# A change to a kernel

A Trainium2 kernel in Tile for eight cores. Each change is traced through the code before it is run; then its result is given, and at the end why.

## The inputs

From the reference program:

~~~python
D_MODEL = 1024
BATCH = 1
SEQ = 1024
DEPTH = 1
GRID_W = 64
CTX_LEN = 256
RET_HEADS = 8
RET_DK = 64
RET_DV = 64
RET_W = RET_HEADS * RET_DK
RET_VW = RET_HEADS * RET_DV
RET_CHUNK = 128
NA_HEADS = 8
NA_DH = 64
NA_W = NA_HEADS * NA_DH
NA_WIN_H = 8
NA_WIN_W = 16
D_FF = 4 * D_MODEL
ROPE_BASE = 10000.0
EPS = 1e-6
NEG_INF = -1e30
IN_COLS = 2 * RET_W + 2 * RET_VW + 3 * NA_W + 2 * D_MODEL
SPLIT_AT = (RET_W, 2 * RET_W, 2 * RET_W + RET_VW, 2 * RET_W + 2 * RET_VW,
            2 * RET_W + 2 * RET_VW + NA_W, 2 * RET_W + 2 * RET_VW + 2 * NA_W,
            2 * RET_W + 2 * RET_VW + 3 * NA_W)
kernel_name = 'hybrid_retention_natten_dit_block'
_drawn_inputs = setup_float32
def setup_float32(seed: int = 0) -> dict:
    key = jax.random.key(0)
    ks = jax.random.split(key, 18)
    def nrm(k, shape, s):
        return jax.random.normal(k, shape, jnp.float32) * s
    base_logit = jnp.asarray(np.log(2.0 ** (5 + np.arange(RET_HEADS)) - 1.0), jnp.float32)
    return {
        'x': nrm(ks[0], (BATCH, SEQ, D_MODEL), 1.0),
        'c': nrm(ks[1], (BATCH, D_MODEL), 1.0),
        'ctx': nrm(ks[2], (BATCH, CTX_LEN, D_MODEL), 1.0),
        'c_ctx': nrm(ks[3], (D_MODEL,), 1.0),
        'w_ada': nrm(ks[4], (DEPTH, D_MODEL, 6 * D_MODEL), 0.5 * D_MODEL ** -0.5),
        'b_ada': nrm(ks[5], (DEPTH, 6 * D_MODEL), 0.02),
        'norm_pre_mix': 1.0 + nrm(ks[6], (DEPTH, D_MODEL), 0.02),
        'norm_post_mix': 1.0 + nrm(ks[7], (DEPTH, D_MODEL), 0.02),
        'norm_pre_ffn': 1.0 + nrm(ks[8], (DEPTH, D_MODEL), 0.02),
        'norm_post_ffn': 1.0 + nrm(ks[9], (DEPTH, D_MODEL), 0.02),
        'w_in': nrm(ks[10], (DEPTH, D_MODEL, IN_COLS), D_MODEL ** -0.5),
        'ret_decay_logit': base_logit[None, None, :] + nrm(ks[11], (DEPTH, 2, RET_HEADS), 0.05),
        'w_ret_out': nrm(ks[12], (DEPTH, RET_VW, D_MODEL), RET_VW ** -0.5),
        'na_rpb': nrm(ks[13], (DEPTH, NA_HEADS, 2 * NA_WIN_H - 1, 2 * NA_WIN_W - 1), 0.02),
        'w_na_out': nrm(ks[14], (DEPTH, NA_W, D_MODEL), NA_W ** -0.5),
        'w_o': nrm(ks[15], (DEPTH, D_MODEL, D_MODEL), D_MODEL ** -0.5),
        'w_ff1': nrm(ks[16], (DEPTH, D_MODEL, D_FF), D_MODEL ** -0.5),
        'w_ff2': nrm(ks[17], (DEPTH, D_FF, D_MODEL), D_FF ** -0.5),
    }
def setup_float32(seed=0):
    import zlib
    import numpy as np
    out = dict(_drawn_inputs(seed))
    spreads = {}
    factors = {'norm_pre_mix': 4.958,
     'norm_post_mix': 22.74,
     'norm_pre_ffn': 30.889,
     'norm_post_ffn': 32.518,
     'na_rpb': 30.199}
    for name, (base, spread) in spreads.items():
        noise = np.random.default_rng([zlib.crc32(name.encode()), seed]).standard_normal(out[name].shape)
        drawn = base * np.exp(spread * noise) if base else spread * noise
        out[name] = __import__('jax').numpy.asarray(drawn.astype(out[name].dtype))
    for name, factor in factors.items():
        out[name] = (out[name] * factor).astype(out[name].dtype)
    return out
def setup_inputs():
    return {k: jnp.asarray(v).astype(jnp.bfloat16) for k, v in setup_float32(0).items()}
~~~

## The kernel

This version passes the check below. Parts that the changes do not touch are left out, as marked.

~~~python
import numpy as np
import ml_dtypes
import concourse.bass as bass
from concourse import mybir
from concourse.libnrt import PhysicalAddress, get_dma_mask_from_physical, logical_to_physical_core_id
BF = mybir.dt.bfloat16
F32 = mybir.dt.float32
ACTF = mybir.ActivationFunctionType
ALU = mybir.AluOpType
AX = mybir.AxisListType
GROUPS = [list(range(8))]
P = 128
BIG = 1e30
OFF = {
    "rbs": 51200,
    "xoT": 81920,
    "za": 141312,
    "ycat": 57856,
    "D": 49152,
    "every": 0,
    "w1_0": 0,
    "w1_1": 8192,
# ... lines 23 to 106 left out
def input_shard_spec():
    c8 = ("core_a", "core_b", "hbm")
    return {
        "na_rpb": (None, c8, None, None),
        "ret_decay_logit": (None, None, c8),
    }
def _tables():
# ... lines 114 to 124 left out
    A = np.maximum(idx[None, :] - idx[:, None], 0).astype(np.float32)
    B = np.maximum(idx[:, None] - idx[None, :], 0).astype(np.float32)
    E = np.where(idx[:, None] < 64, idx[None, :] + 1, P - idx[None, :]).astype(np.float32)
# ... lines 128 to 138 left out
def kernel(tc, ins, outs):
# ... lines 140 to 145 left out
    pad_d = nc.dram_tensor("rpb_pad", [P, 1120], BF)
# ... lines 147 to 153 left out
    def after(dma, inst):
        tc.add_manual_dep(dma.ins, inst.ins.name, sync_dep, reason="pace")
        return dma
# ... lines 157 to 162 left out
    ):
        def T(name, shape, dt):
            return mp.tile(shape, dt, name=name, offset=OFF[name])
        def big():
            return pp.tile([P, 1024], F32, name="big", tag="big")
        def mm():
            return pp.tile([P, 512], F32, name="mm", tag="mm")
        def tp():
            return pp.tile([P, 8, P], BF, name="tp", tag="tp")
        def tpf():
            return pp.tile([P, 512], F32, name="tpf", tag="tp")
        def flat(ap):
            return ap.rearrange("p a b -> p (a b)")
        cb = p.tile([P, cb_np.shape[1]], BF, name="cb")
        cf = p.tile([P, cf_np.shape[1]], F32, name="cf")
        identt = p.tile([P, P], BF, name="ident")
        ident = identt[:]
# ... lines 180 to 184 left out
        ag1 = p.tile([P, 8, 4], F32, name="ag1")
        m2 = p.tile([P, 8, 4], F32, name="m2")
        G = p.tile([P, 8, 256], BF, name="G")
        yT = p.tile([P, 8, P], BF, name="yT")
        cc_cm = tc.collective(replica_groups=GROUPS, shared_outs=[ag1[:], m2[:], G[:], yT[:]], sems=4)
        cc = cc_cm.__enter__()
        def send(i, dst, src, **kw):
            return cc.remote_dma_broadcast_einops(dst, src, remote_sem=cc.sems[i], **kw)
        def recv(i, inc, dst):
            return cc.wait_inc(cc.sems[i], inc, acquire=[dst])
        v1 = T("v1", [16, P], BF)
        v1b = T("v1b", [24, P], BF)
        lg = p.tile([P, 2], BF, name="lg")
        rp = T("rp", [1, 1120], BF)
        ones = p.tile([P, P], BF, name="ones")
        nc.gpsimd.memset(ones[:], 1.0)
        neghalf = p.tile([P, 8], F32, name="neghalf")
# ... lines 202 to 210 left out
        def loadx(i, eng=nc.sync):
            t = T(f"x{i}" if i < 8 else f"c{i - 8}", [P, 1024], BF)
            eng.dma_start(out=t[:], in_=x[i * P:(i + 1) * P, :] if i < 8 else ins["ctx"][0][(i - 8) * P:(i - 7) * P, :])
            xt.append(t)
# ... lines 215 to 220 left out
        def loadw(slot, s):
            return nc.sync.dma_start(out=w7[:, :, slot, :], in_=w_in4[:, :, s, bass.ds(pid * 64, 64)])
# ... lines 223 to 225 left out
        loadw(4, 6)
        def spin(n, w=512):
            d = big()
            for _ in range(n):
                nc.tensor.matmul(d[:, 0:w], lhsT=ones[:], rhs=ones[:].unsqueeze(1).to_broadcast([P, w // P, P]), start=True, stop=True)
        ssx = p.tile([P, 10], F32, name="ssx")
        rsx = p.tile([P, 10], F32, name="rsx")
        xT = T("xT", [P, 8, 1024], BF)
        xcT = T("xcT", [P, 8, 256], BF)
        def xprep(i):
            pt = tp()
            for b in range(8):
                nc.tensor.transpose(pt[:, b, :], xt[i][:, b * P:(b + 1) * P], ident)
            if i == 2:
                nc.scalar.copy(out=xT[:, :, i * P:(i + 1) * P], in_=pt[:])
            elif i < 8:
                nc.vector.tensor_copy(xT[:, :, i * P:(i + 1) * P], pt[:])
            else:
                nc.scalar.copy(out=xcT[:, :, (i - 8) * P:(i - 7) * P], in_=pt[:])
        def stats(i):
            sq = wk.tile([P, 1024], BF, name="sq", tag="sq")
            nc.scalar.activation(out=sq[:], in_=xt[i][:], func=ACTF.Square, scale=1.0 / 32, accum_out=ssx[:, i:i + 1])
            nc.gpsimd.tensor_scalar(out=rsx[:, i:i + 1], in0=ssx[:, i:i + 1], scalar1=1e-6, scalar2=None, op0=ALU.add)
            nc.gpsimd.tensor_tensor(out=rsx[:, i:i + 1], in0=rsx[:, i:i + 1], in1=neghalf[:, 0:1], op=ALU.pow)
        warm = p.tile([P, 1], F32, name="warm")
# ... lines 251 to 255 left out
        vc = p.tile([P, 40], F32, name="vc")
        nc.vector.tensor_copy(vc[:, 0:16], pv[:, 0, 0:16])
        th = p.tile([P, 16], F32, name="th")
        nc.scalar.activation(out=th[:], in_=vc[:, 0:16], func=ACTF.Tanh, scale=0.5)
        nc.vector.tensor_scalar(out=th[:], in0=th[:], scalar1=0.5, scalar2=0.5, op0=ALU.mult, op1=ALU.add)
        sil = p.tile([P, 16], F32, name="sil")
        nc.vector.tensor_tensor(out=sil[:], in0=th[:], in1=vc[:, 0:16], op=ALU.mult)
        sl = p.tile([P, 4, 8], BF, name="sl")
# ... lines 264 to 266 left out
        lf = p.tile([P, 2], F32, name="lf")
        ax = p.tile([P, 2], F32, name="ax")
        u = p.tile([P, 2], F32, name="u")
        nc.scalar.activation(out=ax[:], in_=lg[:], func=ACTF.Abs)
        nc.scalar.activation(out=u[:], in_=ax[:], func=ACTF.Exp, scale=-1.0)
        nc.vector.tensor_scalar(out=u[:], in0=u[:], scalar1=1.0, scalar2=None, op0=ALU.add)
        nc.scalar.activation(out=ax[:], in_=u[:], func=ACTF.Ln)
        nc.vector.tensor_scalar(out=lf[:], in0=lg[:], scalar1=0.0, scalar2=None, op0=ALU.min)
        nc.scalar.activation(out=warm[:], in_=ones[:, 0:1], func=ACTF.Tanh)
        pa = mm()
        for j in range(2):
            for k in range(8):
                nc.tensor.matmul(pa[:, 4 * j:4 * j + 4], lhsT=wada1[:, k, j * P:(j + 1) * P], rhs=sl[:, :, k], start=(k == 0), stop=(k == 7))
        pas = p.tile([P, 8], F32, name="pas")
        nc.vector.tensor_copy(pas[:], pa[:, 0:8])
        pav = pas[:].rearrange("p (j l) -> p j l", l=4)
        am = p.tile([P, 2, 2], F32, name="am")
# ... lines 284 to 290 left out
        nc.sync.dma_start(out=rp[:, 4 * 48 + 16:19 * 48 + 16].rearrange("o (r k) -> o r k", k=48)[:, :, 0:31], in_=ins["na_rpb"][0, 0].unsqueeze(0))
        spin(7)
        xprep(0)
        pv = tp()
        nc.tensor.transpose(pv[:, 0, 0:24], v1b[:], ident[0:24, 0:24])
        nc.vector.tensor_copy(vc[:, 16:40], pv[:, 0, 0:24])
        spin(7)
        for i in range(2):
            stats(i)
        lv = p.tile([P, 1], F32, name="lv")
        ln8 = p.tile([P, 1], F32, name="ln8")
        tmp = wk.tile([P, P], F32, name="mtmp", tag="sw")
        tmp2 = wk.tile([P, P], F32, name="mtmp2", tag="sw")
        dmask = p.tile([P, P], BF, name="dmask")
        qdec = p.tile([P, P], BF, name="qdec")
        g128 = p.tile([P, 1], F32, name="g128")
        kd = p.tile([P, 6], F32, name="kd")
        kde = p.tile([P, 6], F32, name="kde")
# ... lines 309 to 337 left out
        def paced(dma):
            if len(pace) > 1:
                after(dma, pace[-2])
            pace.append(dma)
            return dma
        def loadw1(i):
            w1[i] = T(f"w1_{i}", [P, 8, 512], BF)
            return paced(nc.sync.dma_start(out=w1[i][:], in_=w1v[:, :, i * 512:(i + 1) * 512]))
        def loadw2(n, q):
            w2[n, q] = T(f"w2_{n}{q}", [P, 8, 512], BF)
            return paced(nc.sync.dma_start(out=w2[n, q][:], in_=w2v[:, q * 8:q * 8 + 8, n * 512:(n + 1) * 512]))
        wm = T("wm", [P, 8, 1024], BF)
        paced(nc.sync.dma_start(out=wm[0:64], in_=ins["w_ret_out"][0].rearrange("(h p) f -> p h f", p=64)))
# ... lines 351 to 355 left out
        bb = p.tile([P, 320], BF, name="bb")
        def tokproj(t):
            ps = mm()
            for k in range(8):
                nc.tensor.matmul(ps[:, 0:320], lhsT=xT[:, k, t * P:(t + 1) * P], rhs=flat(wf[:, k, 2:7, :]), start=(k == 0), stop=(k == 7))
            return ps
        def tokevac(t, ps):
            nc.vector.scalar_tensor_tensor(out=flat(tk[:, t]), in0=ps[:, 0:320], scalar=rsx[:, t:t + 1], in1=bb[:], op0=ALU.mult, op1=ALU.add)
        qst = T("qst", [P, 1024], BF)
        kst = T("kst", [P, 1024], BF)
        kcst = p.tile([P, 256], BF, name="kcst")
        sg = p.tile([P, 8, 64], BF, name="sg")
        tg = wk.tile([P, 8, 64], BF, name="tg", tag="gp")
        qk = T("qk", [P, 8, 3, 64], BF)
        kw = T("kw", [P, 8, 2, 64], BF)
        def rope(hf):
            s = slice(hf * 4, hf * 4 + 4)
            sw = wk.tile([P, 4, 2, 64], BF, name="sw", tag="sw")
            for h0, h1 in ((0, 32), (32, 0)):
                nc.vector.tensor_tensor(out=sw[:, :, :, h0:h0 + 32], in0=tk[:, s, 0:4:3, h1:h1 + 32],
                                        in1=sind[:, s, h0:h0 + 32].unsqueeze(2).to_broadcast([P, 4, 2, 32]), op=ALU.mult)
            nc.vector.tensor_tensor(out=qk[:, s, 0:2], in0=tk[:, s, 0:4:3, :], in1=cosd[:, s].unsqueeze(2).to_broadcast([P, 4, 2, 64]), op=ALU.mult)
            nc.vector.tensor_tensor(out=qk[:, s, 0:2], in0=qk[:, s, 0:2], in1=sw[:], op=ALU.add)
            nc.scalar.copy(out=qk[:, s, 2], in_=qk[:, s, 1])
        qkt = {}
        def qkproj(n):
            w = 512 if n < 2 else 256
            ps = mm()
            for k in range(8):
                nc.tensor.matmul(ps[:, 0:w], lhsT=flat((wf if n < 2 else wc)[:, k, 0:2, :]),
                                 rhs=xT[:, k, n * 512:(n + 1) * 512] if n < 2 else xcT[:, k, :], start=(k == 0), stop=(k == 7))
            tt = qkt[n] = wk.tile([P, 512], F32, name="tt", tag="sb")
            nc.vector.tensor_tensor(out=tt[:, 0:w], in0=ps[:, 0:w], in1=rbs[:, n * 512:n * 512 + w], op=ALU.mult)
            kd_ = kst[:, n * 512:(n + 1) * 512] if n < 2 else kcst[:]
            nc.scalar.activation(out=kd_[64:128], in_=tt[64:128, 0:w], func=ACTF.Identity, bias=bt[64:128, n // 2:n // 2 + 1])
            if n < 2:
                s = slice(n * 512, (n + 1) * 512)
                nc.scalar.activation(out=qst[0:64, s].rearrange("p (C r c) -> p r C c", C=4, r=8), in_=tt[0:64, :].rearrange("p (r C c) -> p r C c", C=4, r=8),
                                     func=ACTF.Identity, scale=-0.125, bias=bq[:, 0:1])
                nc.gpsimd.tensor_copy(qst[64:128, s], qst[0:64, s])
        def klow(n):
            w = 512 if n < 2 else 256
            kd_ = kst[:, n * 512:(n + 1) * 512] if n < 2 else kcst[:]
            nc.vector.scalar_tensor_tensor(out=kd_[0:64], in0=qkt[n][64:128, 0:w], scalar=bt[64:128, n // 2:n // 2 + 1], in1=kd_[64:128], op0=ALU.add, op1=ALU.subtract)
        rhl = p.tile([P, 2, 10], BF, name="rhl")
        rsT = p.tile([20, P], BF, name="rsT")
        rbs = T("rbs", [P, 1280], F32)
        def row_rstd():
            nc.vector.tensor_copy(rhl[:, 0, :], rsx[:])
            nc.vector.tensor_tensor(out=rhl[:, 1, :], in0=rsx[:], in1=rhl[:, 0, :], op=ALU.subtract)
        def row_rstd_t():
            prs = tp()
            nc.tensor.transpose(prs[0:20, 0, :], flat(rhl[:]), ident)
            nc.vector.tensor_copy(rsT[:], prs[0:20, 0, :])
        def row_bcast():
            rb = [big(), big()]
            for t in range(10):
                nc.tensor.matmul(rb[t // 8][:, t % 8 * P:(t % 8 + 1) * P], lhsT=sel[:, t, :], rhs=rsT[:], start=True, stop=True)
            nc.scalar.copy(out=rbs[:, 0:1024], in_=rb[0][:])
            nc.scalar.copy(out=rbs[:, 1024:1280], in_=rb[1][:, 0:256])
        m1 = p.tile([P, 2, 16], F32, name="m1")
        amul = p.tile([P, 2, 8], F32, name="amul")
        shb = p.tile([P, 2, 8], BF, name="shb")
# ... lines 419 to 427 left out
        def bias_row(w, l, n):
            ps = mm()
            for k in range(8):
                nc.tensor.matmul(ps[:, 0:n], lhsT=shb[:, l, k:k + 1].to_broadcast([P, P]), rhs=w(k), start=(k == 0), stop=(k == 7))
            return ps
        pb = mm()
        for s_ in (slice(2, 5), slice(5, 7)):
            o = pb[0:2, (s_.start - 2) * 64:(s_.stop - 2) * 64]
            for k in range(8):
                nc.tensor.matmul(o, lhsT=shb[:, :, k], rhs=flat(w7[:, k, s_, :]), start=(k == 0), stop=(k == 7))
        pbs = p.tile([2, 320], BF, name="pbs")
        nc.scalar.copy(out=pbs[:], in_=pb[0:2, 0:320])
# ... lines 440 to 443 left out
        bbc = p.tile([P, 192], BF, name="bbc")
        for l, (o, n) in enumerate(((0, 320), (512, 192))):
            nc.tensor.matmul(pbb[:, o:o + n], lhsT=ident[0:2, l:l + 1].to_broadcast([2, P]), rhs=pbs[:, 0:n], start=True, stop=True)
        nc.scalar.copy(out=bb[:], in_=pbb[:, 0:320])
        gtab = T("gtab", [P, 512], F32)
        def decays():
            nc.gpsimd.tensor_tensor(out=kd[:, 0:2], in0=jr, in1=lf[:], op=ALU.mult)
            nc.gpsimd.tensor_tensor(out=kd[:, 2:6].rearrange("p (a b) -> p a b", b=2), in0=cr.rearrange("p (a b) -> p a b", b=2),
                                    in1=lf[:].unsqueeze(1).to_broadcast([P, 2, 2]), op=ALU.mult)
            nc.gpsimd.tensor_scalar(out=tmp[:], in0=tA, scalar1=lf[:, 0:1], scalar2=None, op0=ALU.mult)
            nc.gpsimd.tensor_scalar(out=tmp2[:], in0=tB, scalar1=lf[:, 1:2], scalar2=None, op0=ALU.mult)
            nc.gpsimd.tensor_tensor(out=tmp[:], in0=tmp[:], in1=tmp2[:], op=ALU.add)
        def decay_exps():
            nc.scalar.activation(out=kde[:], in_=kd[:], func=ACTF.Exp, bias=ln8[:, 0:1])
            nc.scalar.activation(out=dmask[:], in_=tmp[:], func=ACTF.Exp, bias=ln8[:, 0:1])
            nc.scalar.activation(out=qdec[:], in_=tE, func=ACTF.Exp, scale=lv[:, 0:1])
            nc.scalar.activation(out=g128[:], in_=lv[:], func=ACTF.Exp, scale=128.0)
        qfb = T("qfb", [P, 8, P], BF)
        qbb = T("qbb", [P, 8, P], BF)
# ... lines 463 to 475 left out
        def fold_gates(k):
            nc.gpsimd.tensor_tensor(out=wgf[:, k:k + 4, :], in0=wg[:, k:k + 4, :], in1=amul[:, 0, k:k + 4].unsqueeze(2).to_broadcast([P, 4, 256]), op=ALU.mult)
# ... lines 478 to 480 left out
        for v in range(2):
            nb = T(f"nb{v}", [P, 12, 48], BF)
            nc.gpsimd.tensor_tensor(out=nb[:], in0=rm[:, v].unsqueeze(2).to_broadcast([P, 12, 48]), in1=rt[:, 4 - 4 * v:16 - 4 * v, :], op=ALU.subtract)
            nbr.append(nb)
        def bias_table(i):
            v, u = i % 3, 16 - 8 * (i % 3)
            nc.gpsimd.tensor_tensor(out=nbias[i][:, 0:384].rearrange("p (j k) -> p j k", k=32), in0=nbr[i // 3][:, :, u:u + 32],
                                    in1=cm[:, v].unsqueeze(1).to_broadcast([P, 12, 32]), op=ALU.add)
        for i in range(3):
            bias_table(i)
        gv = p.tile([P, 28], F32, name="gv")
        am2 = p.tile([P, 4], F32, name="am2")
        def fold_ctx(k0):
            for k in range(k0, k0 + 4):
                nc.vector.tensor_scalar(out=wc[:, k], in0=w7[:, k, 0:5, :], scalar1=amul[:, 1, k:k + 1], scalar2=None, op0=ALU.mult)
        tokevac(0, tokproj(0))
        for t in range(3, 10):
# ... lines 498 to 502 left out
            if t == 9:
                row_rstd_t()
                pv2 = tp()
                nc.tensor.transpose(pv2[:, 0, 0:28], v2[:], ident[0:28, 0:28])
                nc.vector.tensor_copy(gv[:], pv2[:, 0, 0:28])
            tokevac(t - 2, ps)
# ... lines 509 to 513 left out
        CS = (0, 8, 24, 32)
# ... lines 515 to 517 left out
        xown = p.tile([P, 1024], BF, name="xown")
        xoT = T("xoT", [P, 8, P], BF)
        for c in range(4):
            for q in range(4):
# ... lines 522 to 525 left out
            if c == 2:
                nc.sync.dma_start(out=xown[:], in_=x[bass.ds(pid * P, P), :])
                loadw1(0)
        nc.sync.dma_start(out=xoT[:], in_=xT[:, :, bass.ds(pid * P, P)])
        loadw1(1)
        pbt = mm()
        for k in range(8):
            nc.tensor.matmul(pbt[:, 0:2], lhsT=flat(w7[:, k, 0:2, :]), rhs=shb[:, :, k], start=(k == 0), stop=(k == 7))
        row_bcast()
        fold_ctx(4)
        bt = p.tile([P, 2], F32, name="bt")
        nc.vector.tensor_copy(bt[:], pbt[:, 0:2])
        bq = p.tile([64, 1], F32, name="bq")
# ... lines 539 to 542 left out
        qkproj(0)
        pk = tp()
        for c in range(8):
            nc.tensor.transpose(pk[0:64, c, :], qk[:, c, 0, :], ident)
        bias_table(3)
        bias_table(4)
        qkproj(1)
        klow(0)
        pq = tp()
        for c in range(8):
            nc.tensor.transpose(pq[:, c, :], flat(qk[:, c, 1:3, :]), ident)
        qkproj(2)
        klow(1)
        klow(2)
        nc.scalar.copy(out=kT[:], in_=pk[0:64])
        rsxh = p.tile([P, 8], F32, name="rsxh")
        rinv = p.tile([P, 8], F32, name="rinv")
# ... lines 560 to 564 left out
        def gates(t, ps=None, k1=8):
            k0 = 0
            if ps is None:
                ps = mm()
                nc.tensor.matmul(ps[:, 0:256], lhsT=dgi[:, t, :], rhs=bbg[:], start=True, stop=False)
            else:
                k0 = 6
            for k in range(k0, k1):
                nc.tensor.matmul(ps[:, 0:256], lhsT=xT[:, k, t * P:(t + 1) * P], rhs=wgf[:, k, :], start=False, stop=(k == 7))
            return ps if k1 < 8 else nc.scalar.activation(out=gs[:, t, :], in_=ps[:, 0:256], func=ACTF.Tanh, scale=rsxh[:, t:t + 1])
        nap = {}
        def na_scores(t):
            q_ = qst[:, t * P:(t + 1) * P]
            S = big()
            nc.tensor.matmul(S[:, 0:384], lhsT=q_, rhs=kst[:].rearrange("p (r c) -> p r c", c=64)[:, t // 4 * 4:t // 4 * 4 + 12, CS[t % 4]:CS[t % 4] + 32], start=True, stop=True)
            for h in range(2):
                nc.tensor.matmul(S[:, 384 + h * P:512 + h * P], lhsT=q_, rhs=kcst[:, h * P:(h + 1) * P], start=True, stop=True)
            nap[t] = S
        def na_softmax(t):
            S, w = nap[t], 640
            sb = wk.tile([P, 640], F32, name="sb", tag="sb")
            mn = wk.tile([P, 1], F32, name="mn", tag="mn", bufs=4)
            nc.vector.tensor_tensor_reduce(out=sb[:], in0=S[:, 0:w], in1=nbias[t // 4 * 3 + (0, 1, 1, 2)[t % 4]][:],
                                           scale=1.0, scalar=3e38, op0=ALU.add, op1=ALU.min, accum_out=mn[:])
            pr = wk.tile([P, 640], BF, name="pr", tag="pr")
            sm = wk.tile([P, 1], F32, name="sm", tag="sm", bufs=4)
            nc.scalar.activation(out=pr[:], in_=sb[:], func=ACTF.Exp, scale=-1.0, bias=mn[:, 0:1], accum_out=sm[:])
            nap[t] = (pr, sm)
        def na_transpose(t):
            pr, sm = nap[t]
            pt = tp()
            for j in range(5):
                nc.tensor.transpose(pt[:, j, :], pr[:, j * P:(j + 1) * P], ident)
            prT = wk.tile([P, 5, P], BF, name="prT", tag="prT")
            if t % 2 == 0:
                nc.vector.tensor_copy(prT[:], pt[:, 0:5, :])
            else:
                nc.scalar.copy(out=prT[:], in_=pt[:, 0:5, :])
            rc = wk.tile([P, 1], F32, name="rc", tag="rc", bufs=4)
            nc.vector.reciprocal(out=rc[:], in_=sm[:])
            nap[t] = (prT, rc)
        def na_values(t):
            prT, rc = nap[t]
            on_ = mm()
            for j in range(5):
                vv = vw[t % 4 // 2][:, t % 2, t // 4 + j, :] if j < 3 else ck[:, j - 3, 2, :]
                nc.tensor.matmul(on_[:, 0:64], lhsT=prT[:, j, :], rhs=vv, start=(j == 0), stop=(j == 4))
            nc.vector.tensor_scalar(out=ycat[:, t, 64:128], in0=on_[:, 0:64], scalar1=rc[:, 0:1], scalar2=None, op0=ALU.mult)
        def ada_second():
            pa2 = tpf()
            for j in range(4):
                for k in range(8):
                    nc.tensor.matmul(pa2[:, 2 * j:2 * j + 2], lhsT=wada2[:, k, j * P:(j + 1) * P], rhs=sl[:, 0:4:2, k], start=(k == 0), stop=(k == 7))
            pa2v = pa2[:, 0:8].rearrange("p (j l) -> p j l", l=2)
            nc.vector.tensor_tensor(out=am2[:], in0=pa2v[:, :, 0], in1=gv[:, 24:28], op=ALU.add)
            nc.vector.tensor_tensor(out=am2[:], in0=am2[:], in1=pa2v[:, :, 1], op=ALU.add)
            n = send(1, m2[:], am2[:], repeat="R p c -> S p R c")
            loadw2(1, 2)
            loadw2(1, 3)
            return n
        bbg = p.tile([P, 256], BF, name="bbg")
        pbg = bias_row(lambda k: wg[:, k, :], 0, 256)
        nc.scalar.copy(out=bbg[:], in_=pbg[:, 0:256])
        nc.scalar.copy(out=qT[:], in_=pq[:])
        for h in (0, 4):
            nc.gpsimd.tensor_tensor(out=dgi[:, h:h + 4, :], in0=ident.unsqueeze(1).to_broadcast([P, 4, P]), in1=rinv[:, h:h + 4].unsqueeze(2).to_broadcast([P, 4, P]), op=ALU.mult)
        bias_table(5)
        na_scores(0)
# ... lines 633 to 639 left out
        ck = p.tile([P, 2, 3, 64], BF, name="ck")
        for t in range(2):
            ps = mm()
            for k in range(8):
                nc.tensor.matmul(ps[:, 0:192], lhsT=xcT[:, k, t * P:(t + 1) * P], rhs=flat(wc[:, k, 2:5, :]), start=(k == 0), stop=(k == 7))
# ... lines 645 to 648 left out
        loadw1(3)
        for q_, h in ((qfb, slice(0, 64)), (qbb, slice(64, 128))):
            nc.gpsimd.tensor_tensor(out=q_[h], in0=qT[h], in1=qdec[h].unsqueeze(1).to_broadcast([64, 8, P]), op=ALU.mult)
        nc.scalar.activation(out=tg[:], in_=tk[:, :, 4, :], func=ACTF.Tanh, scale=0.5)
        nc.gpsimd.tensor_scalar(out=tg[:], in0=tg[:], scalar1=1.0, scalar2=None, op0=ALU.add)
        nc.gpsimd.tensor_tensor(out=sg[:], in0=tg[:], in1=tk[:, :, 4, :], op=ALU.mult)
        Rb = T("Rb", [P, 512], BF)
        Rs = Rb[:].rearrange("p (e s) -> p s e", s=8)
        def ret_states():
            pss = tpf()
            pse = pss[:].rearrange("p (e s) -> p s e", s=8)
            for t in range(2):
                nc.tensor.matmul(pse[:, 0, :], lhsT=flat(ckw[:, t]), rhs=ck[:, t, 1, :], start=(t == 0), stop=(t == 1))
            for c in range(7):
                nc.tensor.matmul(pse[0:64, c + 1, :], lhsT=kw[:, c, 0, :], rhs=tk[:, c, 1, :], start=True, stop=True)
                nc.tensor.matmul(pse[64:128, c + 1, :], lhsT=kw[:, 7 - c, 1, :], rhs=tk[:, 7 - c, 1, :], start=True, stop=True)
            nc.vector.tensor_tensor_scan(out=Rb[:], data0=gtab[:], data1=pss[:], initial=0.0, op0=ALU.mult, op1=ALU.add)
        m2f = m2[:].rearrange("p r j -> p (r j)")
        amul2 = p.tile([P, 8], F32, name="amul2")
        gg = p.tile([P, 2, 8], BF, name="gg")
        GT = p.tile([P, 1024], BF, name="gt")
        def second_modulation():
            nc.vector.scalar_tensor_tensor(out=amul2[:], in0=m2f[:, 16:24], scalar=1.0, in1=gv[:, 8:16], op0=ALU.add, op1=ALU.mult)
            nc.vector.tensor_tensor(out=gg[:, 0, :], in0=m2f[:, 0:8], in1=gv[:, 0:8], op=ALU.mult)
            nc.vector.tensor_tensor(out=gg[:, 1, :], in0=m2f[:, 24:32], in1=gv[:, 16:24], op=ALU.mult)
        def ff_x_operand():
            xa = wk.tile([P, 8, 129], BF, name="xa", tag="sb")
            nc.gpsimd.tensor_tensor(out=xa[:, :, 0:128], in0=xoT[:], in1=amul2[:].unsqueeze(2).to_broadcast([P, 8, P]), op=ALU.mult)
            nc.gpsimd.tensor_copy(xa[:, :, 128], m2f[:, 8:16])
            return xa
        def ff_x(xa):
            pA = big()
            fx = wk.tile([P, 2, 2, 129], F32, name="fx", tag="sb")
            for j in range(4):
                o = pA[:, j // 2 * 512 + j % 2 * 129:j // 2 * 512 + j % 2 * 129 + 129]
                for k in range(8):
                    nc.tensor.matmul(o, lhsT=w1[0][:, k, j * P:(j + 1) * P], rhs=xa[:, k, :], start=(k == 0), stop=(k == 7))
            for h in range(2):
                nc.scalar.copy(out=fx[:, h], in_=pA[:, h * 512:h * 512 + 258].rearrange("p (j c) -> p j c", j=2))
            return fx
        def gate_rows():
            for n in range(2):
                ps = mm()
                for b in range(4):
                    nc.tensor.matmul(ps[:, b * P:(b + 1) * P], lhsT=gg[:, 0, 4 * n + b:4 * n + b + 1].to_broadcast([P, P]), rhs=ident, start=True, stop=True)
                nc.scalar.copy(out=GT[:, n * 512:(n + 1) * 512], in_=ps[:])
        At = T("At", [P, 8, P], BF)
        osq = T("osq", [P, 8, 64], F32)
        on = T("on", [P, 8, 64], BF)
        ors = p.tile([P, 8], F32, name="ors")
        oss = p.tile([P, 8], F32, name="oss")
        def ret_scores(h):
            pA = tpf()
            for c in range(4):
                nc.tensor.matmul(pA[:, c * P:(c + 1) * P], lhsT=kT[:, 4 * h + c, :], rhs=qT[0:64, 4 * h + c, :], start=True, stop=True)
            nc.vector.tensor_tensor(out=At[:, 4 * h:4 * h + 4], in0=pA[:].rearrange("p (c i) -> p c i", i=P), in1=dmask[:].unsqueeze(1).to_broadcast([P, 4, P]), op=ALU.mult)
        def ret_values():
            po = tpf()
            for c in range(8):
                o = po[:, c * 64:(c + 1) * 64]
                nc.tensor.matmul(o, lhsT=At[:, c, :], rhs=tk[:, c, 1, :], start=True, stop=False)
                nc.tensor.matmul(o, lhsT=qfb[:, c, :], rhs=Rs[:, c, :], start=False, stop=False)
                nc.tensor.matmul(o, lhsT=qbb[:, c, :], rhs=Rs[:, 7 - c, :], start=False, stop=True)
            pov = po[:].rearrange("p (c e) -> p c e", e=64)
            nc.scalar.activation(out=osq[:], in_=pov, func=ACTF.Square, scale=0.25)
            nc.vector.tensor_tensor(out=on[:], in0=pov, in1=sg[:], op=ALU.mult)
        ysb = T("ysb", [P, 8, P], BF)
        def y_na(py, t0, t1, copy):
            R, c0, c1 = t0 // 4, t0 % 4, (t1 - 1) % 4 + 1
            o = flat(ysb[64:128, 4 * R:4 * R + 4]).rearrange("p (r C c) -> p C r c", C=4, c=16)[:, c0:c1]
            return copy(out=o, in_=py[64:128, t0:t1, :].rearrange("p C (r c) -> p C r c", c=16))
        for t in range(8):
            na_transpose(t)
            if t < 6:
                na_scores(t + 2)
                na_softmax(t + 2)
            if t == 1:
                ret_states()
            if t in (0, 2):
                ret_scores(t // 2)
            if t == 3:
                ret_values()
            if t < 7:
                gates(t)
            else:
                pg = gates(t, k1=6)
            if t == 6:
                py = tp()
                for c in range(6):
                    nc.tensor.transpose(py[:, c, :], ycat[:, c, :], ident)
            na_values(t)
            if t == 6:
                nc.vector.tensor_copy(ysb[0:64, 0:6], py[0:64, 0:6])
                y_na(py, 0, 4, nc.vector.tensor_copy)
                y_na(py, 4, 6, nc.vector.tensor_copy)
            if t == 4:
                nc.vector.tensor_reduce(out=oss[:], in_=osq[:], axis=AX.X, op=ALU.add)
                nc.gpsimd.tensor_scalar(out=ors[:], in0=oss[:], scalar1=4e-6, scalar2=None, op0=ALU.add)
                nc.gpsimd.tensor_tensor(out=ors[:], in0=ors[:], in1=neghalf[:], op=ALU.pow)
                nc.gpsimd.tensor_tensor(out=ycat[:, :, 0:64], in0=on[:], in1=ors[:].unsqueeze(2).to_broadcast([P, 8, 64]), op=ALU.mult)
                recv(1, nM, m2[:])
            if t == 5:
                second_modulation()
                xa = ff_x_operand()
        gates(7, pg)
        py2 = tp()
        for t in range(6, 8):
            nc.tensor.transpose(py2[:, t, :], ycat[:, t, :], ident)
        nc.vector.tensor_copy(ysb[0:64, 6:8], py2[0:64, 6:8])
        y_ = y_na(py2, 6, 8, nc.vector.tensor_copy)
# ... lines 759 to 772 left out
        ssxo = p.tile([P, 1], F32, name="ssxo")
        sq = wk.tile([P, 1024], BF, name="sq", tag="sq")
        nc.scalar.activation(out=sq[:], in_=xown[:], func=ACTF.Square, scale=1.0 / 32, accum_out=ssxo[:])
        nc.gpsimd.tensor_scalar(out=ssxo[:], in0=ssxo[:], scalar1=1e-6, scalar2=None, op0=ALU.add)
        Gf = flat(G[:])
        mt = wk.tile([P, 1024], BF, name="mt", tag="sq")
        mT = wk.tile([P, 8, P], BF, name="mT", tag="sq")
        yps = [mm(), mm(), tpf()]
        Y = [slice(0, 512), slice(512, 768), slice(768, 1024)]
        def merge(q):
            s = slice(q * 256, (q + 1) * 256)
            pRN = big()
            pR, pN2 = pRN[:, 0:512], pRN[:, 512:1024]
            for h in range(8):
                nc.tensor.matmul(pR[:, 0:256], lhsT=yT[0:64, h, :], rhs=wm[0:64, h, s], start=(h == 0), stop=(h == 7))
                nc.tensor.matmul(pN2[:, 0:256], lhsT=yT[64:128, h, :], rhs=wm[64:128, h, s], start=(h == 0), stop=(h == 7))
            ma = wk.tile([P, 256], BF, name="ma", tag="pr")
            nc.vector.scalar_tensor_tensor(out=ma[:], in0=Gf[:, s], scalar=1.0, in1=pR[:, 0:256], op0=ALU.add, op1=ALU.mult)
            mb = wk.tile([P, 256], BF, name="mb", tag="prT")
            nc.vector.scalar_tensor_tensor(out=mb[:], in0=Gf[:, 1024 + q * 256:1024 + (q + 1) * 256], scalar=1.0, in1=pN2[:, 0:256], op0=ALU.add, op1=ALU.mult)
            nc.vector.tensor_tensor(out=mt[:, s], in0=ma[:], in1=mb[:], op=ALU.add)
        def merge_t(q):
            pt = tp()
            for b in range(2):
                nc.tensor.transpose(pt[:, b, :], mt[:, (q * 2 + b) * P:(q * 2 + b + 1) * P], ident)
            nc.scalar.mul(mT[:, q * 2:q * 2 + 2, :], pt[:, 0:2, :], 0.5)
        def merge_o(q, ns=(0, 1, 2)):
            for k in range(2 * q, 2 * q + 2):
                for n in ns:
                    nc.tensor.matmul(yps[n][:, 0:Y[n].stop - Y[n].start], lhsT=mT[:, k, :], rhs=wo[:, k, Y[n]], start=(k == 0), stop=(k == 7))
        merge(0)
        merge(1)
        merge_t(0)
        merge(2)
        merge_t(1)
        merge_o(0)
        merge(3)
        merge_t(2)
        merge_o(1)
        merge_t(3)
        for n in range(3):
            for q in range(2, 4):
                merge_o(q, (n,))
        zt = tp()
        za = T("za", [P, 8, P], BF)
        def z_transpose(b0, b1):
            for b in range(b0, b1):
                nc.tensor.transpose(zt[:, b, :], zb[:, b * P:(b + 1) * P], ident)
        def z_evac(b0, b1):
            nc.vector.tensor_copy(za[:, b0:b1], zt[:, b0:b1])
        spin(2)
        def rstd(o, ss, tag):
            v = p.tile([P, 1], F32, name="v" + tag)
            nc.gpsimd.tensor_scalar(out=v[:], in0=ss[:, 0:1], scalar1=ss[:, 1:2], scalar2=1e-6, op0=ALU.add, op1=ALU.add)
            nc.gpsimd.tensor_tensor(out=o[:], in0=v[:], in1=neghalf[:, 0:1], op=ALU.pow)
            return v
        def square(src, s, acc):
            sq2 = wk.tile([P, 512], BF, name="sq2", tag="sw")
            nc.scalar.activation(out=sq2[:, 0:s.stop - s.start], in_=src[:, s], func=ACTF.Square, scale=1.0 / 32, accum_out=acc)
        H = [slice(0, 512), slice(512, 1024)]
        x1 = T("xr", [P, 1024], BF)
        zb = T("zb", [P, 1024], BF)
        ssy = p.tile([P, 3], F32, name="ssy")
        zz = p.tile([P, 3], F32, name="zz")
        xz = p.tile([P, 3], F32, name="xz")
        ssz = p.tile([P, 1], F32, name="ssz")
        rsy = p.tile([P, 1], F32, name="rsy")
        rsz = p.tile([P, 1], F32, name="rsz")
        def gate_y(n):
            nc.vector.tensor_tensor(out=zb[:, Y[n]], in0=yps[n][:, 0:Y[n].stop - Y[n].start], in1=GT[:, Y[n]], op=ALU.mult)
        def prod(s_, n):
            sx = wk.tile([P, 512], BF, name="sx", tag="prT")
            nc.vector.tensor_tensor_reduce(out=sx[:], in0=zb[:, s_], in1=xown[:, s_], scale=1.0 / 512,
                                           scalar=xz[:, n - 1:n] if n else 0.0, op0=ALU.mult, op1=ALU.add, accum_out=xz[:, n:n + 1])
        def square_y(n):
            square(yps[n], slice(0, Y[n].stop - Y[n].start), ssy[:, n:n + 1])
        gate_y(0)
        square_y(0)
        prod(H[0], 0)
        square_y(2)
        gate_y(1)
        square_y(1)
        gate_y(2)
        z_transpose(0, 4)
        z_evac(0, 4)
        z_transpose(4, 8)
        z_evac(4, 8)
        spin(3)
        pP = big()
        for j in range(4):
            for k in range(8):
                nc.tensor.matmul(pP[:, j * P:(j + 1) * P], lhsT=w1[0][:, k, j * P:(j + 1) * P], rhs=za[:, k, :], start=(k == 0), stop=(k == 7))
        for h in range(2):
            square(zb, H[h], zz[:, h:h + 1])
        nc.gpsimd.tensor_tensor(out=ssy[:, 0:1], in0=ssy[:, 0:1], in1=ssy[:, 1:2], op=ALU.add)
        vy = rstd(rsy, ssy[:, 0:3:2], "y")
        r2 = p.tile([P, 1], F32, name="r2")
        nc.vector.reciprocal(out=r2[:], in_=vy[:])
        nc.vector.tensor_scalar(out=zz[:, 2:3], in0=zz[:, 0:1], scalar1=r2[:, 0:1], scalar2=ssxo[:, 0:1], op0=ALU.mult, op1=ALU.add)
        prod(H[1], 1)
        nc.vector.scalar_tensor_tensor(out=zz[:, 2:3], in0=zz[:, 1:2], scalar=r2[:, 0:1], in1=zz[:, 2:3], op0=ALU.mult, op1=ALU.add)
        nc.vector.scalar_tensor_tensor(out=ssz[:], in0=xz[:, 1:2], scalar=rsy[:, 0:1], in1=zz[:, 2:3], op0=ALU.mult, op1=ALU.add)
        nc.vector.tensor_scalar(out=ssz[:], in0=ssz[:], scalar1=1e-6, scalar2=None, op0=ALU.max)
        nc.gpsimd.tensor_tensor(out=rsz[:], in0=ssz[:], in1=neghalf[:, 0:1], op=ALU.pow)
        dz = p.tile([P, 2, P], BF, name="dz")
        nc.vector.tensor_scalar(out=dz[:, 0, :], in0=ident, scalar1=rsz[:, 0:1], scalar2=None, op0=ALU.mult)
        nc.vector.tensor_scalar(out=dz[:, 1, :], in0=ident, scalar1=rsz[:, 0:1], scalar2=rsy[:, 0:1], op0=ALU.mult, op1=ALU.mult)
        h2T = T("h2T", [P, 8, P], BF)
        pz = [mm(), mm(), tpf(), tpf()]
        pzb = {b: (pz[i], slice(n * P, (n + 1) * P)) for i, bs in enumerate(((0, 1), (4, 5), (2, 3), (6, 7))) for n, b in enumerate(bs)}
        for b, (pt, s_) in pzb.items():
            nc.tensor.matmul(pt[:, s_], lhsT=xown[:, b * P:(b + 1) * P], rhs=dz[:, 0, :], start=True, stop=False)
            nc.tensor.matmul(pt[:, s_], lhsT=zb[:, b * P:(b + 1) * P], rhs=dz[:, 1, :], start=False, stop=True)
        for b, (pt, s_) in pzb.items():
            if b < 4:
                nc.vector.tensor_scalar(out=h2T[:, b, :], in0=pt[:, s_], scalar1=amul2[:, b:b + 1], scalar2=m2f[:, 8 + b:9 + b], op0=ALU.mult, op1=ALU.add)
            else:
                nc.scalar.activation(out=h2T[:, b, :], in_=pt[:, s_], func=ACTF.Identity, scale=amul2[:, b:b + 1], bias=m2f[:, 8 + b:9 + b])
        for i in range(2):
            nc.tensor.matmul(pP[:, 512 + i * P:512 + (i + 1) * P], lhsT=ones[:], rhs=dz[:, i, :], start=True, stop=True)
        rr = p.tile([P, 2, P], BF, name="rr")
        nc.scalar.copy(out=rr[:], in_=pP[:, 512:768].rearrange("p (i c) -> p i c", i=2))
        for n in range(2):
            nc.vector.scalar_tensor_tensor(out=x1[:, H[n]], in0=zb[:, H[n]], scalar=rsy[:, 0:1], in1=xown[:, H[n]], op0=ALU.mult, op1=ALU.add)
        hid = []
        KO = (0, 4, 1, 5, 2, 6, 3, 7)
        for q in range(1, 8):
            r = wk.tile([P, 512], BF, name="r", tag="pr")
            if q == 1:
                pq2, pq3 = big(), [mm(), mm()]
                o = [pq2[:, 0:P], pq2[:, 512:512 + P], pq3[0][:, 0:P], pq3[1][:, 0:P]]
                for k in KO:
                    for j in range(4):
                        nc.tensor.matmul(o[j], lhsT=w1[q][:, k, j * P:(j + 1) * P], rhs=h2T[:, k, :], start=(k == 0), stop=(k == 7))
                nc.scalar.activation(out=r[:, 0:256].rearrange("p (b c) -> p b c", b=2), in_=pq2[:].rearrange("p (b c) -> p b c", b=2)[:, :, 0:P], func=ACTF.Relu)
                for h in range(2):
                    nc.scalar.activation(out=r[:, 256 + h * P:384 + h * P], in_=pq3[h][:, 0:P], func=ACTF.Relu)
            else:
                ps = tpf() if q == 2 else mm()
                for j in range(4):
                    for k in range(8):
                        nc.tensor.matmul(ps[:, j * P:(j + 1) * P], lhsT=w1[q][:, k, j * P:(j + 1) * P], rhs=h2T[:, k, :], start=(k == 0), stop=(k == 7))
                nc.scalar.activation(out=r[:], in_=ps[:], func=ACTF.Relu)
            h_ = T(f"hid{q}", [P, 4, P], BF)
            nc.vector.tensor_tensor(out=flat(h_[:]), in0=r[:], in1=r[:], op=ALU.mult)
            hid.append(h_)
            if q == 1:
                t2 = wk.tile([P, 4, P], F32, name="t2", tag="sb")
                fxv = fx[:].rearrange("p h j c -> p (h j) c")
                nc.vector.tensor_tensor(out=t2[:], in0=pP[:, 0:512].rearrange("p (j c) -> p j c", j=4), in1=rr[:, 1, :].unsqueeze(1).to_broadcast([P, 4, P]), op=ALU.mult)
                nc.vector.tensor_tensor(out=fxv[:, :, 0:128], in0=fxv[:, :, 0:128], in1=rr[:, 0, :].unsqueeze(1).to_broadcast([P, 4, P]), op=ALU.mult)
                nc.vector.tensor_tensor(out=t2[:], in0=t2[:], in1=fxv[:, :, 0:128], op=ALU.add)
                r0 = wk.tile([P, 4, P], BF, name="r0", tag="pr")
                for j in range(4):
                    nc.vector.tensor_scalar(out=r0[:, j, :], in0=t2[:, j, :], scalar1=fxv[:, j, 128:129], scalar2=0.0, op0=ALU.add, op1=ALU.max)
                h0 = T("hid0", [P, 4, P], BF)
                nc.vector.tensor_tensor(out=h0[:], in0=r0[:], in1=r0[:], op=ALU.mult)
                hid.insert(0, h0)
        rs2 = p.tile([P, 1], F32, name="rs2")
        ss2 = p.tile([P, 1], F32, name="ss2")
# ... lines 933 to 938 left out
        def ffn2(g, n, c, ps, f0=0, f1=32):
            for f in range(f0, f1):
                nc.tensor.matmul(ps[:, c * 64:(c + 1) * 64], lhsT=w2[n, f // 8][:, f % 8, c * P:(c + 1) * P], rhs=hid[f // 4][:, f % 4, g * 64:(g + 1) * 64],
                                 start=(f == 0), stop=(f == 31))
        def gate2(g, n, ps):
            psv = ps[:, 0:256].rearrange("p (c t) -> p c t", t=64)
            b = slice(4 * n, 4 * n + 4)
            nc.scalar.activation(out=sqT[:, g, b], in_=psv, func=ACTF.Square, scale=1.0 / 32)
            nc.vector.tensor_tensor(out=zT[:, g, b], in0=psv, in1=gg[:, 1, b].unsqueeze(2).to_broadcast([P, 4, 64]), op=ALU.mult)
        def rows(g, n, pt, pss):
            t = slice(g * 64, g * 64 + 64)
            for c in range(4):
                nc.tensor.matmul(pss[t, n:n + 1], lhsT=sqT[:, g, 4 * n + c, :], rhs=ones[:, 0:1], start=(c == 0), stop=(c == 3))
            for c in range(4):
                nc.tensor.transpose(pt[t, 4 * n + c, :], zT[:, g, 4 * n + c, :], ident)
        def finish(g, pt, pss):
            t = slice(g * 64, g * 64 + 64)
            nc.vector.tensor_scalar(out=ss2[t], in0=pss[t, 0:1], scalar1=pss[t, 1:2], scalar2=1e-6, op0=ALU.add, op1=ALU.add)
            nc.gpsimd.tensor_tensor(out=rs2[t], in0=ss2[t], in1=neghalf[t, 0:1], op=ALU.pow)
            nc.vector.scalar_tensor_tensor(out=fin[t, H[0]], in0=flat(pt[t, 0:4, :]), scalar=rs2[t, 0:1], in1=x1[t, H[0]], op0=ALU.mult, op1=ALU.add)
            nc.scalar.mul(flat(zT[t, g, 0:8, :]), flat(pt[t, 4:8, :]), rs2[t, 0:1])
            nc.vector.tensor_tensor(out=fin[t, H[1]], in0=flat(zT[t, g, 0:8, :]), in1=x1[t, H[1]], op=ALU.add)
            nc.sync.dma_start(out=out_v[t, 0], in_=fin[t])
        def gather(cc, g):
            t = slice(g * 64, g * 64 + 64)
            for arm in tc.SwitchCoreId([mybir.EngineType.Pool], n=128):
                rank = arm.logical % 8
                base = arm.logical - rank
                home = logical_to_physical_core_id(base, arm.node_id_4)
                if rank:
                    to = PhysicalAddress.from_phys(home)
                    for n in range(2):
                        cc.remote_dma(every[t, rank - 1, H[n]], fin[t, H[n]], remote_sem=cc.sems[2 * g + n], pid=to.pnc, routing_id=to.rid,
                                      dma_engine_mask=get_dma_mask_from_physical(arm.pa.phys, home))
                else:
                    if g == 0:
                        cc.wait_entry_barrier(synchronizes=[every[:]])
# ... lines 976 to 980 left out
        with tc.collective(replica_groups=GROUPS, shared_outs=[every[:]], sems=4) as cc:
            pts = [tp(), tp()]
            psss = [big(), big()]
            def half(g, n, ps, c0, c1):
                for c in range(c0, c1):
                    ffn2(g, n, c, ps)
            p00, p10 = mm(), mm()
            for f0, f1 in ((0, 28), (28, 32)):
                ffn2(0, 0, 0, p00, f0, f1)
# ... lines 990 to 993 left out
            rows(0, 0, pts[0], psss[0])
            p01 = mm()
            half(0, 1, p01, 0, 4)
            gate2(0, 1, p01)
# ... lines 998 to 1001 left out
            gather(cc, 0)
            p11 = mm()
            half(1, 1, p11, 0, 1)
            rows(1, 0, pts[1], psss[1])
# ... lines 1006 to 1011 left out
~~~

## The check

Each version is built for the chip and then run in the instruction-level simulator with its race detector on. The run must end, and the outputs must be finite and agree with the reference within bounds. A version can fail by a data race, a semaphore race, a deadlock, NaN or inf, wrong values, a read of memory that it has not written, or a refusal by the build. The simulator fills memory that was never written with NaN and refuses most reads of bytes that still belong to an earlier tile. Tile gives a tile its slot at its first write; tiles of one tag take their slots in the order in which the code first writes them, while other ready work may be reordered; a deadlock over slots is found when the kernel is built.

## Change 1, to the kernel above

~~~diff
--- before.py
+++ after.py
@@ -710,8 +710,8 @@
                 nc.tensor.matmul(o, lhsT=qfb[:, c, :], rhs=Rs[:, c, :], start=False, stop=False)
                 nc.tensor.matmul(o, lhsT=qbb[:, c, :], rhs=Rs[:, 7 - c, :], start=False, stop=True)
             pov = po[:].rearrange("p (c e) -> p c e", e=64)
+            nc.vector.tensor_tensor(out=on[:], in0=pov, in1=sg[:], op=ALU.mult)
             nc.scalar.activation(out=osq[:], in_=pov, func=ACTF.Square, scale=0.25)
-            nc.vector.tensor_tensor(out=on[:], in0=pov, in1=sg[:], op=ALU.mult)
         ysb = T("ysb", [P, 8, P], BF)
         def y_na(py, t0, t1, copy):
             R, c0, c1 = t0 // 4, t0 % 4, (t1 - 1) % 4 + 1
@@ -873,7 +873,7 @@
         nc.vector.scalar_tensor_tensor(out=zz[:, 2:3], in0=zz[:, 1:2], scalar=r2[:, 0:1], in1=zz[:, 2:3], op0=ALU.mult, op1=ALU.add)
         nc.vector.scalar_tensor_tensor(out=ssz[:], in0=xz[:, 1:2], scalar=rsy[:, 0:1], in1=zz[:, 2:3], op0=ALU.mult, op1=ALU.add)
         nc.vector.tensor_scalar(out=ssz[:], in0=ssz[:], scalar1=1e-6, scalar2=None, op0=ALU.max)
-        nc.gpsimd.tensor_tensor(out=rsz[:], in0=ssz[:], in1=neghalf[:, 0:1], op=ALU.pow)
+        nc.gpsimd.tensor_scalar(out=rsz[:], in0=ssz[:], scalar1=1e-6, scalar2=-0.5, op0=ALU.max, op1=ALU.pow)
         dz = p.tile([P, 2, P], BF, name="dz")
         nc.vector.tensor_scalar(out=dz[:, 0, :], in0=ident, scalar1=rsz[:, 0:1], scalar2=None, op0=ALU.mult)
         nc.vector.tensor_scalar(out=dz[:, 1, :], in0=ident, scalar1=rsz[:, 0:1], scalar2=rsy[:, 0:1], op0=ALU.mult, op1=ALU.mult)
~~~

### Trace

1. The diff has two hunks.
   - Hunk 1, in `ret_values`: the VectorE product into `on` now comes before the ScalarE `Square` into `osq`. Both read the PSUM tile `po` (tag "tp"); `sg` is read as before. Shapes and operands are unchanged.
   - Hunk 2, after `ssz` is clamped: `rsz` comes from one GpSimd `tensor_scalar` with immediates 1e-6 (max) and -0.5 (pow), in place of a GpSimd `tensor_tensor` pow against `neghalf[:, 0:1]`. Buffers are `ssz` and `rsz`, both [P, 1] F32 in pool `p`.

2. Hunk 1, data flow. Does either instruction depend on the other's output? `osq[:]` is written from `pov`; `on[:]` is written from `pov` and `sg[:]`. Neither reads what the other writes, unless their fixed offsets overlap. `osq` is [P, 8, 64] F32, 2048 bytes per partition; `on` is BF, 1024 bytes. Both come from `T` with offsets in the omitted part of `OFF`. Both are live together in either order: `osq` is read at `t == 4` by `tensor_reduce(out=oss[:], in_=osq[:])`, and `on` is read at `t == 4` by the GpSimd product into `ycat`. An overlap would therefore destroy one of them in the old order too, giving wrong values there, so the passing version shows the two are disjoint.

3. Hunk 1, earlier tiles. Could the first write of `on` or `osq` now come before the release of an older tile at the same bytes? `T` names fixed offsets in pool `mp`, and the tiles are created before `ret_values` in unchanged order. Only the two adjacent first writes swap. Each waits for the release of whatever older tile covers its own bytes. A cycle would need one of these to wait for a tile whose last reader comes after it in the code. Nothing between the two writes is a reader of another tile except the two instructions themselves, whose inputs are `po` and `sg`. `sg` must not share bytes with `osq`: it comes from `p`, not `mp`. That closes the question.

4. Hunk 1, PSUM. Two engines read the same bank, `po`, a full 512-column F32 bank. The Trainium skill's PSUM page says two engines touching one bank and quadrant at once collide, reads included. Under Tile the bank tracker serializes such pairs of two engines within a tensor, in program order: ScalarE now waits for VectorE instead of the reverse. The matmuls into `po` precede both. The release of the slot waits for both accessors, so the next "tp" tile after `po` (the `tp()` of `na_transpose(4)`, or the next in order) is first written after both reads. The order of first writes by tag is the same.

5. Hunk 1, downstream. At `t == 4`, `oss` is reduced on VectorE after `osq`. ScalarE's `Square` ends a little later, a matter of time only. The value of `on` is the same.

6. Hunk 2, semantics. Previously: rsz = ssz ** -0.5 with `neghalf`. The name, and its use for `ors` and `rs2`, points to -0.5, though its memset is in an omitted part. Now: max(ssz, 1e-6) ** -0.5. The line above is retained, `nc.vector.tensor_scalar(out=ssz[:], ... scalar1=1e-6, ... op0=ALU.max)`, so the second max changes nothing: a value at or above 1e-6 stays. With op0=max first and op1=pow second, the operand order is (in0 max s1) pow s2, as with the printed `op0=ALU.mult, op1=ALU.add` in `th`, where 0.5·x + 0.5 is the meaning. So base and exponent are not exchanged. For ssz near 1 the result is near 1; at the floor it is 1000. Both are finite.

7. Hunk 2, legality. Is pow as a second scalar op accepted on GpSimd? Printed GpSimd calls include `tensor_scalar` with `op0=ALU.add, op1=ALU.add` in `rstd` and `tensor_tensor` with `op=ALU.pow`, so the two-op form and the pow op each occur on that engine. Pow with an immediate in `tensor_scalar` is not printed, and the Trainium skill does not say that GpSimd refuses it. `rstd` also gives a [P, 1] pointer and an immediate together; two immediates, as fp32, are a simpler operand form. Both operands sit in SBUF, so the ban on GpSimd touching PSUM is not met.

8. Hunk 2, ordering. The input `ssz` is written by VectorE and read on GpSimd: Tile emits the wait from the tracked write. `rsz` is then read by both `dz` instructions on VectorE as a per-partition scalar, tracked as before. `neghalf` loses one reader; `finish` still reads it later. No wait is removed with a block.

9. Weighing. Hunk 1 exchanges two independent readers of one bank, and the bank serialization covers them. Hunk 2 is the same function with a redundant clamp. The riskiest access is the two-operation `tensor_scalar` with pow on GpSimd; what supports it is that both the two-op form and pow are already executed there. The forecast is a pass, with a small residue for a refusal of the op pair.

Verdict before the run: it passes the check (chance of passing: 91 in 100).

### Result

The version was refused by the build.

~~~text
AssertionError: tensor_scalar on nc.gpsimd: op0=max and op1=pow must each be one of bypass, add, subtract, mult, max, min, is_equal, is_gt, is_ge, is_le, is_lt, the Pool engine's TENSOR_SCALAR op set (neuron-cc: NCC_IXCG966 "Instruction engine check failed (Pool)"; a bit-vector op pair is a Vector-engine-only form there, NCC_IBIR766). not_equal and the bit-vector ops run on nc.vector.tensor_scalar; divide, pow, mod and abs_max on neither engine's tensor_scalar
~~~

## Trying a fix

The build refuses the `tensor_scalar` on `nc.gpsimd` with `op0=max` and `op1=pow`. Both operations must be in the Pool engine's TENSOR_SCALAR set: `max` is in it, `pow` is not, and the message adds that `pow` runs on neither engine's `tensor_scalar`. The only such call is the new line that writes `rsz` in hunk 2. The other printed powers, for `rsx`, `ors`, `rs2` and in `rstd`, are `tensor_tensor` calls against `neghalf`. A repair can supply the power through that form. Moving the call to VectorE would be refused too. The clamp at 1e-6 needs no new place, since the `tensor_scalar` on `ssz` just above already applies it. So only this line goes back, and the exchange in `ret_values` stays.

~~~diff
--- before.py
+++ after.py
@@ -874,5 +874,5 @@
         nc.vector.scalar_tensor_tensor(out=ssz[:], in0=xz[:, 1:2], scalar=rsy[:, 0:1], in1=zz[:, 2:3], op0=ALU.mult, op1=ALU.add)
         nc.vector.tensor_scalar(out=ssz[:], in0=ssz[:], scalar1=1e-6, scalar2=None, op0=ALU.max)
-        nc.gpsimd.tensor_scalar(out=rsz[:], in0=ssz[:], scalar1=1e-6, scalar2=-0.5, op0=ALU.max, op1=ALU.pow)
+        nc.gpsimd.tensor_tensor(out=rsz[:], in0=ssz[:], in1=neghalf[:, 0:1], op=ALU.pow)
         dz = p.tile([P, 2, P], BF, name="dz")
         nc.vector.tensor_scalar(out=dz[:, 0, :], in0=ident, scalar1=rsz[:, 0:1], scalar2=None, op0=ALU.mult)
~~~

The restored line is the one the passing kernel built, with both inputs and the output [P, 1] F32, and `ssz` is still clamped on VectorE before it. No allocation or count changes. What remains new is the exchange in `ret_values`, which the refusal kept from being run: `on` is now written before `osq`, both reading `po`. Neither reads the other's output, and the tracked accesses order the two engines. The residue is a dependency through offsets not printed. Chance of passing: 95 in 100.

The patched version passed the check.

The pass confirms that the refused line was the whole fault of the build and that the exchange in `ret_values` passes beside the restored power; the patched version was not run on a chip. The patch cures the fault, for the check. It gives up the second hunk: `rsz` again takes its exponent from `neghalf`, and the clamp is left to VectorE alone. No other printed place needs mending.

## Why change 1 failed

The rule comes from the message: on GpSimd each operation of a `tensor_scalar` must belong to a fixed set, and the power is outside it. The set is tied to the instruction form, not to shape, memory or order. Before the change the power went through `tensor_tensor` with the exponent read from `neghalf`, a form that the build accepts on this engine.

On a chip. The build refuses this version, so no program exists and nothing reaches a chip.

The trace in hindsight. Step 7 went wrong. It asked the right question, "Is pow as a second scalar op accepted on GpSimd?", and answered it with "the two-op form and the pow op each occur on that engine". That joined two different instructions: the two-op `tensor_scalar` in `rstd` uses `ALU.add` twice, and every pow printed in the kernel before the change is a `tensor_tensor`.

The printed code held a strong sign. `ors`, `rsx`, `rs2`, `rsy` and `rsz` all take their power through `tensor_tensor` with `neghalf`. For `rsx` and `ors` this comes directly after a GpSimd `tensor_scalar` add with `scalar2=None`. A second op slot left free in both places points to a form that is not available. Step 7 also leaned on knowing of no refusal, which shows nothing. Step 9 named this access the riskiest and then repeated the same support. On the swap, step 2 is right that neither instruction reads what the other writes, but its argument from an overlap is false. Tile makes the later first write wait for the last use of the earlier tile on its bytes, so nothing is destroyed. In the new order an overlap would make `osq` wait for the product into `ycat`, which needs `ors` and so `osq`: a deadlock. The offsets are in left-out lines, and the pass of the patched version excludes that. Step 4 is right that Tile orders the two reads of `po`, but it is false that the next "tp" tile must wait for them. That tag has at least two slots, since `yps[2]` stays live while `merge_t(2)` fills another tile of the tag; only the tile that takes the slot of `po` waits for both reads.

To carry over. When a change folds an operation into another instruction on the same engine, check that operation for that exact instruction, not for the engine. A constant tile and an extra instruction used at every such place in the passing code suggest that the folded form is refused.
